# A change to a kernel

A Trainium2 kernel in raw Bass. Each change is traced through the code before it is run; then its result is given, and at the end why.

## The inputs

From the reference program:

~~~python
D_MODEL = 1024
BATCH = 1
SEQ = 512
DEPTH = 2
DEC_BATCH = 8
DEC_SEQ = 16
PAST_LEN = 512
CHUNK = 64
Q_BLOCK = 128
MIX_DIM = D_MODEL
D_FF = 2816
FFN_RES = 0.5
EPS = 1e-6
MLA_HEADS = 8
MLA_NOPE = 64
MLA_ROPE = 32
MLA_V = 64
MLA_Q_LORA = 256
MLA_KV_LORA = 128
ROPE_THETA = 10000.0
MLA_SCALE = (MLA_NOPE + MLA_ROPE) ** -0.5
ML_HEADS = 4
ML_DK = 64
ML_DV = 64
ML_CONV = 4
HG_HEADS = 4
HG_DK = 64
HG_DV = 64
SPLIT_SIZES = (MLA_Q_LORA, MLA_KV_LORA, MLA_ROPE,
               2 * ML_HEADS * ML_DK, ML_HEADS * ML_DV, ML_HEADS * ML_DV, ML_HEADS, ML_HEADS,
               HG_HEADS * HG_DK, HG_HEADS * HG_DK, HG_HEADS * HG_DV, HG_HEADS * HG_DV)
IN_DIM = sum(SPLIT_SIZES)
kernel_name = 'hybrid_stream_mla_mlstm_hgrn2_step'
~~~

The reference program's inputs, by name, type and shape:

~~~text
x_prompt: float32 [1, 512, 1024]
x_sample: float32 [8, 16, 1024]
cache_ckv: float32 [2, 8, 512, 128]
cache_kpe: float32 [2, 8, 512, 32]
state_mlstm_c: float32 [2, 8, 4, 64, 64]
state_mlstm_n: float32 [2, 8, 4, 64]
state_mlstm_m: float32 [2, 8, 4]
state_mlstm_conv: float32 [2, 8, 3, 512]
state_hgrn: float32 [2, 8, 4, 64, 64]
ln_gains: float32 [2, 6, 1024]
w_ffn_in: float32 [2, 2, 1024, 5632]
w_ffn_out: float32 [2, 2, 2816, 1024]
w_in: float32 [2, 1024, 2472]
w_out: float32 [2, 1024, 1024]
mla_q_norm: float32 [2, 256]
mla_kv_norm: float32 [2, 128]
mla_w_uq: float32 [2, 256, 768]
mla_w_uk: float32 [2, 128, 8, 64]
mla_w_uv: float32 [2, 128, 8, 64]
ml_conv_w: float32 [2, 4, 512]
ml_conv_b: float32 [2, 512]
ml_gate_bias: float32 [2, 2, 4]
hg_lb_raw: float32 [2, 256]
hg_norm: float32 [2, 64]
~~~

## The kernel

This version passes the check below. Parts that the changes do not touch are left out, as marked.

~~~python
from contextlib import ExitStack
import numpy as np
import concourse.bass as bass
from concourse import mybir
F32 = mybir.dt.float32
F32R = mybir.dt.float32r
U8 = mybir.dt.uint8
ACT = mybir.ActivationFunctionType
ALU = mybir.AluOpType
AX_X = mybir.AxisListType.X
P = 128
LAYERS, D, DFF = 2, 1024, 2816
TP, NSEQ, TS = 512, 8, 16
T = TP + NSEQ * TS
# ... lines 15 to 24 left out
MH, DK = 4, 64
# ... lines 26 to 44 left out
            k = n - (base + PART_AT[p] + tiles)
            if 0 <= k < DOWN:
                return k % DEEP
    return DEEP - 1 if n == WOUT + OUT_UNITS - 1 else n % 2
LOADED_BY = [buffer_of(n) for n in range(UNITS)]
LOADS = [LOADED_BY.count(b) for b in range(DEEP)]
LOAD_INC = 64
C_CQ, C_CKV, C_KPE, C_QK, C_V, C_O, C_I, C_F = 0, 256, 384, 416, 928, 1184, 1440, 1444
C_HQ, C_HF, C_HI, C_HG = 1448, 1704, 1960, 2216
PRE_ADD, POST_AT = KD - 1, (0, 11, 21, 32)
SWEPT = KD // 2
QUARTERS = KD // 2
BLK = QUARTERS * P
PRODUCTS = ((0, True), (2, True), (1, False), (0, False), (1, False), (3, True), (2, False))
LASTP = len(PRODUCTS) - 1
GROUPS = (slice(0, 1), slice(1, 3), slice(3, 5), slice(5, 6), slice(6, 7))
FREED_BY, FIRST_FREED = (0, 2, 4, 5), (4, 5, 7, 7, 7)
G_A11, G_S12, G_A12S3, G_A22, G_S4 = range(5)
STRASSEN = HT - PARTS[0]
COPY_P1, COPY_U2, COPY_U3 = range(3)
GATE_1, C22, C21 = range(3)
S1, S3, S2, S4_ = range(4)
XC_SUM, XC_LO4 = (0, 1, 4, 5), 2 * QUARTERS
SQ_PRE = {0: 0, 1: 20, 2: 40}
SQ_POST = {0: 8, 1: 28, 2: 48}
EVICT_AT = {0: 0, 1: 4, 2: 6}
HALF_AT = {0: 0, 1: 4, 2: 6}
FIRST_LAST = {0: FFN_UNITS - 1, 1: FFN1 - 1, 2: UNITS - 1}
HALVED = 5
PIECES = [(c, slice(h * (T // 2), (h + 1) * (T // 2))) for h in range(2) for c in range(HALVED)] + \
    [(c, slice(0, T)) for c in range(HALVED, KD)]
NPC, LATE = len(PIECES), 2
LEAD, LEAD_START = HALVED - 2, 8
X_ACT, X_DVE = 5, 3
X_PS, X_BANK = (1, 2, 4, 5, 6), (4, 6, 0, 4, 6)
SPLIT_PRE = {0: 0, 1: NPC, 2: 2 * NPC + KD}
SPLIT_MIX = 2 * NPC
G_LN, G_Q, G_KV, G_CW, G_CB, G_END = 0, 48, 50, 51, 67, 71
NB_COLS = G_END - G_Q
LEVELS = (64, 32, 16, 8, 4, 2, 1)
NLEV = len(LEVELS) + 1
LEVEL_STEPS = [(n, tuple(range(t, min(t + 2, PT_ if n < 3 else TILES))))
               for n in range(NLEV) for t in range(0, PT_ if n < 3 else TILES, 2)]
THIRD = (1, 4)
def shape_constants():
    inv = (10000.0 ** (-np.arange(0, ROPE, 2, dtype=np.float32) / ROPE)).astype(np.float32)
    pos = np.concatenate([np.arange(TP), np.tile(PAST + np.arange(TS), NSEQ)]).astype(np.float32)
    ang = inv[:, None] * pos[None, :]
    rope = np.concatenate([np.cos(ang)] * 2 + [-np.sin(ang), np.sin(ang)]).astype(np.float32)
    swap = np.zeros((P, P + ROPE), np.float32)
    for j in range(ROPE):
        swap[NOPE + (j + ROPE // 2) % ROPE, QK + j] = 1.0
        swap[[NOPE + j, QK + j], P + j] = 1.0
    s, t = np.arange(P)[:, None], np.arange(P)[None, :]
    causal = np.where(s <= t, 0.0, -FAR)
    streams = np.where((s <= t) & (s // TS == t // TS), 0.0, -FAR)
    masks = np.stack([causal, streams], axis=1).astype(np.float32)
    level = np.zeros((P, NLEV, P), np.float32)
    for n, h in enumerate(LEVELS):
        level[:, n] = (s // (2 * h) == t // (2 * h)) & (s % (2 * h) < h) & (t % (2 * h) >= h)
    level[:, NLEV - 1] = s == t
    starts = np.zeros(T, bool)
    starts[0:TP:P] = True
    starts[TP::TS] = True
    going = np.broadcast_to(1.0 - starts.astype(np.float32), (P, T))
    drop = np.zeros((MH, T), np.float32)
# ... lines 111 to 117 stand in the diff
    owner = (np.arange(P)[:, None] // TS == np.arange(NSEQ)[None, :]).astype(np.float32)
    return {"c_rope": rope, "c_swap": swap, "c_mask": masks, "c_level": level.astype(np.uint8),
            "c_going": np.ascontiguousarray(going), "c_drop": drop, "c_select": select, "c_pair": pair, "c_owner": owner,
            "c_ident": np.eye(P, dtype=np.float32), "c_ones": np.ones((P, P), np.float32)}
class Event:
    def __init__(self, sem, per_layer, credit=0):
        self.sem, self.per_layer, self.credit = sem, per_layer, credit
    def nth(self, l, k):
        return self.sem, l * self.per_layer + (k + 1 + self.credit)
class Step:
    def __init__(self, event, k):
        self.event, self.sem, self.k = event, event.sem, k
    def nth(self, l, k):
        return self.event.nth(l, self.k + k)
class Chain:
    def __init__(self, eng, sem):
        self.eng, self.sem, self.n = eng, sem, 0
    def link(self, ins):
        self.n += 1
        ins.then_inc(self.sem, 1)
        self.eng.wait_ge(self.sem, self.n)
def encoder(nc, A, O):
    ctx = ExitStack()
    ctx.enter_context(nc.allow_non_contiguous_dma(reason="single columns of small states and biases"))
    def tile(stack, name, shape, dt=F32):
        return stack.enter_context(nc.sbuf_tensor(name, shape, dt))
    def sem(name):
        return ctx.enter_context(nc.semaphore(name))
    def steps(name, n):
        whole = event(name, n)
        return [Step(whole, k) for k in range(n)]
    def event(name, per_layer, credit=0):
        return Event(sem(name), per_layer, credit)
    X = tile(ctx, "x", [P, KD, T])
    Y = tile(ctx, "y", [P, KD, T])
    s_w = ExitStack()
    RAW = tile(s_w, "raw", [P, 2, 2048])
    RAWF = RAW[:, :, :].rearrange("p j n -> p (j n)")
    RAWK = RAW[:, :, :].rearrange("p j (k n) -> p j k n", n=256)
    s_w.close()
    QKC = tile(ctx, "qkc", [P, 4, T])
    G3 = tile(ctx, "g3", [P, T])
    s_w = ExitStack()
    GOING = tile(s_w, "going", [MH, T])
    s_w.close()
    GT = tile(ctx, "gt", [P, TILES, P])
    CNT = tile(ctx, "cnt", [P, 4, NSEQ * 3])
    DGB = tile(ctx, "dgb", [P, 2, 12])
    M0 = tile(ctx, "m0", [MH, NSEQ])
    MPV = tile(ctx, "mpv", [MH, 12])
    GE = tile(ctx, "ge", [MH, 12])
    WIE = tile(ctx, "wie", [MH, 12])
    tile(ctx, "raw_rest", [P, 4096 - 6 * T - 96 - 2 * 12 - NSEQ - 36])
    s_w = ExitStack()
    W = tile(s_w, "w", [P, 2, KD, 2, 256], F32R)
    WH, WL = W[:, :, :, 0, :], W[:, :, :, 1, :]
    WF = W[:, :, :, :, :].rearrange("p j k s n -> p (j k s n)")
    s_w.close()
    s_w = ExitStack()
    WRAW = tile(s_w, "wraw", [P, KD, 2, 256])[:, :, 1, :]
    tile(s_w, "gap_s4", [P, 7 * 1024 - 4096])
    S4 = tile(s_w, "s4", [P, BLK])
    s_w.close()
    DD0 = tile(ctx, "dd0", [P, 2, T])
    QK0 = tile(ctx, "qk0", [P, 2, T])
    DD1 = tile(ctx, "dd1", [P, 2, T])
    LVL = tile(ctx, "lvl", [P, NLEV, P], U8)
    AT = tile(ctx, "at", [P, TILES, 2, 2, P])
# ... lines 186 to 191 stand in the diff
    ONES = tile(ctx, "ones", [P, P])
    PAR = tile(ctx, "par", [P, LAYERS * G_END + 2 * LAYERS])
    GBIAS = tile(ctx, "gbias", [36, LAYERS])
    HGN = tile(ctx, "hgn", [P, LAYERS, DK])
    HB = tile(ctx, "hb", [P, LAYERS, 6])
    COLS = tile(ctx, "cols", [P, TILES + 1])
    RT, EPSC = COLS[:, 0:TILES], COLS[:, TILES:TILES + 1]
    SPIN = tile(ctx, "spin", [P, 1], F32R)
    PS = ctx.enter_context(nc.psum_tensor("ps", [P, 8, 512], F32))
    SY, SX = UB[:, 0, :], UB[:, 1, :]
    END_X, END_Y = (0, 6, 0, 6, 0), (4, 6, 0, 4, 6)
    psf = PS[:, :, :].rearrange("p b n -> p (b n)")
    s_io = ExitStack()
    XIO = tile(s_io, "xio", [P, TILES, D])
    s_yg = ExitStack()
    YG = tile(s_yg, "yg", [P, KD, T])
    s_yg.close()
    s_io.close()
    s_xn = ExitStack()
    XH = tile(s_xn, "xh", [P, KD, T], F32R)
    XL = tile(s_xn, "xl", [P, KD, T], F32R)
    s_in = ExitStack()
    XIN = tile(s_in, "xin", [P, TILES, D])
    PROW = tile(s_in, "prow", [P, 2, P])
    HROW = tile(s_in, "hrow", [1, LAYERS * DK])
    LB = tile(s_in, "lb", [P, 4, 2])
    s_in.close()
    s_h = ExitStack()
    tile(s_h, "gap_t4", [P, HMAX * T + PARTS[0] * T])
    T4 = tile(s_h, "t4", [P, QUARTERS, HALF])
    s_h.close()
    s_h = ExitStack()
    tile(s_h, "gap_nw", [P, 2 * HMAX * T])
    NW = tile(s_h, "nw", [P, 2, KD, 2, 256], F32R)
    NH, NL = NW[:, :, :, 0, :], NW[:, :, :, 1, :]
    s_h.close()
    s_h = ExitStack()
    HH = tile(s_h, "hh", [P, HMAX, T], F32R)
    HL = tile(s_h, "hl", [P, HMAX, T], F32R)
    TC = tile(s_h, "tc", [P, 2, 3, QUARTERS, HALF], F32R)
    SB = tile(s_h, "sb", [P, 2, BLK])
    s_h.close()
    s_hg, s_vo, s_ml, s_mla = ExitStack(), ExitStack(), ExitStack(), ExitStack()
    HI = tile(s_hg, "hi", [P, TILES, MH, DK])
    HGG = tile(s_hg, "hgg", [P, TILES, MH, DK])
    s_im = ExitStack()
    CSS = tile(s_im, "css", [P, 2, NSEQ, 2 * AUG])
    CST = tile(s_im, "cst", [P, 2, 2 * AUG])
    s_im.close()
    HQ = tile(s_hg, "hq", [P, 2, T])
    HF = tile(s_hg, "hf", [P, 2, T])
    VA = tile(s_vo, "va", [P, TILES, MH, AUG])
    OG = tile(s_vo, "og", [P, TILES, MH * DK])
    EXTP = tile(s_ml, "extp", [P, 4, TP + 3])
    EXTS = tile(s_ml, "exts", [P, 4, NSEQ, TS + 3])
    MISC = tile(s_ml, "misc", [P, T])
    CQ = tile(s_mla, "cq", [P, 2, T])
    CKVT = tile(s_mla, "ckvt", [P, T])
    KPER = tile(s_mla, "kper", [P, T])
    WUQ = tile(s_mla, "wuq", [P, 2, H, P])
    WUK = tile(s_mla, "wuk", [P, H, NOPE])
    WUV = tile(s_mla, "wuv", [P, H * 64])
    s_mla.close()
    tile(s_ml, "gap_oo", [P, 16])
    VMSK = tile(s_ml, "vmsk", [P, NSEQ, MH * AUG])
    MASKR = tile(s_ml, "maskr", [P, 2, P], F32R)
# ... lines 258 to 263 stand in the diff
    SS = tile(s_ml, "ss", [P, 2, NSEQ, P])
    s_ml.close()
    s_ho = ExitStack()
    QE = tile(s_ho, "qe", [P, 2, T])
    KDF = tile(s_ho, "kdf", [P, 2, T])
    ST = tile(s_ho, "st", [P, 2, P])
    OO = tile(s_ho, "oo", [P, 2, MH, DK])
    s_ho.close()
    s_ho = ExitStack()
    WRAW3 = tile(s_ho, "wraw3", [P, KD, 256])[:, :, :]
    s_ho.close()
    s_vo.close()
    s_hg.close()
    s_xn.close()
    s_w = ExitStack()
    QLAT = tile(s_w, "qlat", [P, NSEQ, H, TS])
    QPE = tile(s_w, "qpe", [P, NSEQ, H, TS])
    CTOK = tile(s_w, "ctok", [P, TILES, KVL])
    s_p = ExitStack()
    WUKT = tile(s_p, "wukt", [NOPE, H, P])
    QT = tile(s_p, "qt", [P, 2, T])
    KT = tile(s_p, "kt", [P, 2, TP])
    VM = tile(s_p, "vm", [P, PT_, H * 64])
    PB = tile(s_p, "pb", [P, 2, TP])
    PTB = tile(s_p, "ptb", [P, 2, TP])
    s_p.close()
    CC2 = tile(s_w, "cc2", [P, 2, 4, KVL])
    CK2 = tile(s_w, "ck2", [P, 2, 4, ROPE])
    CT = tile(s_w, "ct", [P, 2, PAST])
    SP = tile(s_w, "sp", [P, 2, PAST + TS])
    PNEW = tile(s_w, "pnew", [P, NSEQ, P])
    SPT = tile(s_w, "spt", [P, 2, T])
    OLAT = tile(s_w, "olat", [P, H, P])
    KN = tile(s_w, "kn", [ROPE, P])
    tile(s_w, "gap_mx", [P, 608])
    MX = tile(s_w, "mx", [P, 4, 4])
    SUMS = tile(s_w, "sums", [P, 2, PT_, 2])
    RS = tile(s_w, "rs", [P, PT_, 2])
    s_w.close()
    ROPET, SWAP, PAIR, KPT = UB[NOPE:P, 0, :], UB[0:QK, 1, 0:P], UB[NOPE:P, 1, P:P + ROPE], GB
    TAP = MISC[:, :]
    SC, DROP = PB[0:NSEQ * 3, 0, :], KPER[0:MH, :]
    s_w = ExitStack()
    QG = tile(s_w, "qg", [P, 2, T])
    DARG = tile(s_w, "darg", [P, MH, P])
    WT = tile(s_w, "wt", [P, 2, MH, P])
    KW = tile(s_w, "kw", [P, 2, MH, DK])
    HM = tile(s_w, "hm", [P, 2, MH * DK])
    OSQ = tile(s_w, "osq", [P, MH, DK])
    KDT = tile(s_w, "kdt", [P, 2, MH * DK])
    DEN = tile(s_w, "den", [P, 2, MH])
    ORM = tile(s_w, "orm", [P, 2, MH])
    tile(s_w, "gap_xl", [P, 7168 - 4624])
    QM = tile(s_w, "qm", [P, 2, 2, P])
    IM = tile(s_w, "im", [P, NSEQ, MH * DK])
    QM2 = tile(s_w, "qm2", [P, 2, 2, P])
    s_w.close()
    y45 = Y[:, 4:6, :].rearrange("p c t -> p (c t)")
    CC = [y45[:, b * 512:(b + 1) * 512].rearrange("p (k c) -> p k c", k=4) for b in range(2)] + \
        [CC2[:, b, :, :] for b in range(2)]
    CK = [y45[:, 1024 + b * P:1024 + (b + 1) * P].rearrange("p (k c) -> p k c", k=4) for b in range(2)] + \
        [CK2[:, b, :, :] for b in range(2)]
    DD, QKL = (DD0, DD1), (QK0, QK1)
    AT_HALF = TILES * 2
    ATB = AT[:, :, :, :, :].rearrange("p t e g q -> p (t e g) q")
    PTA = ATB[:, AT_HALF:2 * AT_HALF, :]
    BC, KK = HF, Y[:, 6:8, :]
# ... lines 331 to 390 left out
    gab_sb, gd_sb = steps("gates_dve", 2)
# ... lines 392 to 479 left out
    def _(sp):
# ... lines 481 to 525 left out
        def mixers(l):
# ... lines 527 to 537 left out
            bring(ml_in, SEL[:, :, :], A["c_select"])
# ... lines 539 to 589 left out
    def _(pe):
# ... lines 591 to 1062 left out
                if i == 0 and h % 2 and h + 1 < H:
                    pair_keys(l, h // 2 + 1)
                if i == 2 and h + 2 < H:
                    head_queries(l, h + 2, 0)
                if i == 3 and h + 1 < H:
                    head_latents(l, h + 1)
                if n + 1 < NT:
                    attend_transpose(l, n + 1)
                if n % 8 == 2 and n > 8:
                    pair_rows(l, n // 8 - 1)
                if n == NT - 3:
                    gate_columns(l)
                if n == NT - 1:
                    pe.wait_ge(*gt_sb.nth(l, 0))
                    stream_keys(l, 0)
                    stream_rope_keys(l, 0)
                if h % 2:
                    attend_values(l, n)
            pair_rows(l, H // 2 - 1)
            pe.wait_ge(*exp_sb.nth(l, NT - 1))
            held(pe)
            spin(PS[:, 4, :], 2)
            pe.wait_ge(*kn_sb.nth(l, 0))
            pe.wait_ge(*pn_zero.nth(l, 1))
            stream_scores(l, 0)
            pe.wait_ge(*o_sb.nth(l, H // 2 - 1))
            level_step(l, 0)
            stream_keys(l, 1)
            stream_rope_keys(l, 1)
            level_step(l, 1)
            stream_transpose(l, 0)
            stream_scores(l, 1)
            level_step(l, 2)
            m = 3
            for b in range(NSEQ):
                if b + 2 < NSEQ:
                    stream_keys(l, b + 2)
                    stream_rope_keys(l, b + 2)
                level_step(l, m)
                if b + 1 < NSEQ:
                    stream_transpose(l, b + 1)
                if b + 2 < NSEQ:
                    stream_scores(l, b + 2)
                if b == NSEQ - 1:
                    stream_values(l, b)
                level_step(l, m + 1)
                if b < NSEQ - 1:
                    stream_values(l, b)
                m += 2
                if b in THIRD:
                    level_step(l, m)
                    m += 1
            pe.wait_ge(*ol_sb.nth(l, NSEQ - 1))
            for h in range(H):
                row = 64 * (h % 2)
                mm = pe.matmul(PS[row:row + 64, 3, (h // 2) * P:(h // 2 + 1) * P], WUV[:, h * 64:(h + 1) * 64],
                               OLAT[:, h, :], start=True, stop=True)
            mm.then_inc(uo_ps.sem, 1)
            pe.wait_ge(*lv_sb.nth(l, NLV - 1))
        def recurrent(l):
            def front(t):
                cut = slice(t * P, (t + 1) * P)
                if t:
                    pe.wait_ge(*wexp_sb.nth(l, t - 1))
                else:
                    pe.wait_ge(*mr_sb.nth(l, 0))
# ... lines 1129 to 1135 stand in the diff
                    pe.wait_ge(*csilu_sb.nth(l, 1))
                    pe.wait_ge(*spt_sb.nth(l, NSEQ - 1))
                else:
                    pe.wait_ge(*wt_sb.nth(l, t - 1))
                    pe.wait_ge(*kw_sb.nth(l, t - 1))
                    if t >= 2:
                        pe.wait_ge(*qg_sb.nth(l, t - 2))
                for h in range(MH):
                    rows = slice(64 * (h % 2), 64 * (h % 2) + 64)
                    pe.matmul(PS[:, 1 + h % 2, h // 2 * P:h // 2 * P + P], QKC[rows, 2 + h // 2, cut],
                              QKC[rows, h // 2, cut], start=True, stop=True)
                for g in range(2):
                    pe.transpose(PS[:, 1, 256 + g * P:256 + (g + 1) * P], QKC[:, 2 + g, cut], IDENT[:, :])
                    if t:
                        pe.matmul(PS[:, 2, 256 + g * P:256 + (g + 1) * P], SELG[:, g, :], UB[:, 0, cut],
                                  start=True, stop=True)
                if t:
                    pe.wait_ge(*kdt_sb.nth(l, t - 1))
                else:
                    pe.wait_ge(*kd_sb.nth(l, 1))
                    pe.wait_ge(*mla_done.nth(l, 0))
                for g in range(2):
                    mm = pe.transpose(PS[:, 3, g * P:(g + 1) * P], KDF[:, g, cut], IDENT[:, :])
                mm.then_inc(mk_ps.sem, 1)
            def mlstm_out(t):
                cut = slice(t * P, (t + 1) * P)
                if t:
                    pe.wait_ge(*hm_sb.nth(l, t - 1))
                    pe.wait_ge(*qg_sb.nth(l, t - 1))
                if 0 < t < PT_:
                    pe.wait_ge(*cst_sb.nth(l, t - 1))
                    for g in range(2):
                        pe.matmul(PS[:, 5, g * 130:(g + 1) * 130], QG[:, g, cut], CST[:, g, :],
                                  start=g == 0, stop=False, skip_group_check=True)
                if t == PT_:
                    pe.wait_ge(*qm_sb.nth(l, 0))
                    pe.wait_ge(ml_st, 16 + (l + 1) * 128)
                    for i in range(4):
                        own = slice(32 * i, 32 * i + 32)
                        for g in range(2):
                            for b in range(2):
                                pe.matmul(PS[own, 5, g * 130:(g + 1) * 130], QM[:, g, b, own], CSS[:, g, 2 * i + b, :],
                                          start=g == 0 and b == 0, stop=False, skip_group_check=True)
                pe.wait_ge(*wt_sb.nth(l, t))
                for h in range(MH):
                    mm = pe.matmul(PS[:, 5, h * AUG:(h + 1) * AUG], WT[:, t % 2, h, :], VA[:, t, h, :],
                                   start=t == 0 and h == 0, stop=True, skip_group_check=True)
                mm.then_inc(mo_ps.sem, 1)
            def mlstm_update(t):
                pe.wait_ge(*kw_sb.nth(l, t))
                if t:
                    pe.wait_ge(*cst_sb.nth(l, t - 1))
                kw = KW[:, t % 2, :, :].rearrange("p h d -> p (h d)")
                for g in range(2):
                    mm = pe.matmul(PS[:, 6, g * 130:(g + 1) * 130], kw[:, g * P:(g + 1) * P],
                                   VA[:, t, 2 * g:2 * g + 2, :], start=True, stop=True)
                mm.then_inc(upd_ps.sem, 1)
            def sample_mlstm_update():
                pe.wait_ge(*kw_sb.nth(l, PT_))
                pe.wait_ge(*kdt_sb.nth(l, PT_))
                pe.wait_ge(*msk_sb.nth(l, 0))
                kw = KW[:, PT_ % 2, :, :].rearrange("p h d -> p (h d)")
                for h in range(MH):
                    row = 64 * (h % 2)
                    for k in range(2):
                        mm = pe.matmul(PS[row:row + 64, 2 * (h // 2) + k, 0:4 * AUG], kw[:, h * DK:(h + 1) * DK],
# ... lines 1202 to 1306 left out
    def _(act):
        chain = Chain(act, act_chain)
        def run(out, in_, func, **kw):
            return nc.scalar.activation(out, in_, func, **kw)
# ... lines 1311 to 1423 left out
        def high_h(l, j, k, done):
            act.wait_ge(*done)
            run(HH[:, k, :], UB[:, j, :], ACT.Copy).then_inc(hh_ready.sem, 1)
# ... lines 1427 to 1448 left out
        def strassen_up(l, f, p, base):
# ... lines 1450 to 1454 left out
            for q in range(n):
# ... lines 1456 to 1476 left out
                run(UB[:, j, N1], b, ACT.Copy).then_inc(pc_sb.sem, 1)
# ... lines 1478 to 1593 left out
        def mla(l):
# ... lines 1595 to 1647 left out
            def gates_exp():
                act.wait_ge(*gd_sb.nth(l, 0))
# ... lines 1650 to 1652 left out
                run(WIE[:, 0:PT_], UB[0:MH, 0, ENDS_P], ACT.Exp)
                chain.link(run(WIE[:, PT_:12], UB[0:MH, 0, ENDS_S], ACT.Exp))
                run(UB[0:MH, 0, :], UB[0:MH, 0, :], ACT.Exp).then_inc(ge_sb.sem, 1)
# ... lines 1656 to 1678 left out
            transposed(0)
            for n in range(NT):
                h, i = divmod(n, PT_)
                if i == 1 and h + 1 < H:
                    head_queries(h + 1, 1)
                if i == 0 and h:
                    latent_queries(h)
                if n + 1 < NT:
                    transposed(n + 1)
                if n % 8 == 2 and n > 8:
                    pair_rows(n // 8 - 1)
                if n + 2 < NT:
                    probabilities(n + 2)
                if i == 0 and h % 2 and h + 1 < H:
                    head_keys(h + 1)
                if i == 2:
                    if h + 2 < H:
                        head_queries(h + 2, 0)
                    if h % 2 and h + 2 < H:
                        head_keys(h + 2)
                if n in (0, 3, 13, 21):
                    decays(l, (0, 3, 13, 21).index(n))
                if n == 1:
                    gates_in()
                if n == 4:
                    gates_log()
                if n in (2, 5, 6, 8):
                    first_tap((2, 5, 6, 8).index(n))
                if n == 17:
                    gates_exp()
                if n == NT - 3:
                    gate_columns()
            def stream_keys(b):
                act.wait_ge(*ct_ps.nth(l, b))
                if b >= 2:
                    act.wait_ge(*ss_ps.nth(l, b - 2))
                run(CT[:, b % 2, :], PS[:, 0, :], ACT.Copy)
                run(KPT[0:ROPE, b % 2, 0:PAST], PS[0:ROPE, 1, :], ACT.Copy).then_inc(ct_sb.sem, 1)
            def stream_exp(b):
                act.wait_ge(*snm_sb.nth(l, b))
                if b >= 2:
                    act.wait_ge(*spt_ps.nth(l, b - 2))
                run(SP[:, b % 2, :], psf[:, 4 * 512:4 * 512 + PAST + TS], ACT.Exp,
                    bias=MX[:, b % 2, 1:2], accum_out=MX[:, b % 2, 2:3]).then_inc(sexp_sb.sem, 1)
            def stream_transposed(b):
                act.wait_ge(*spt_ps.nth(l, b))
                if b >= 2:
                    act.wait_ge(*spv_ps.nth(l, b - 2))
                run(SPT[:, b % 2, :], psf[:, 1024:1024 + T], ACT.Copy).then_inc(spt_sb.sem, 1)
            act.wait_ge(stored, l * (16 * LAYER_STORES) + 16 * 6)
            stream_keys(0)
            run(KN[:, :], KPER[NOPE:QK, TP:T], ACT.Copy).then_inc(kn_sb.sem, 1)
            pair_rows(H // 2 - 1)
            stream_exp(0)
            stream_keys(1)
            stream_transposed(0)
            stream_exp(1)
            for b in range(NSEQ):
                if b + 2 < NSEQ:
                    stream_keys(b + 2)
                if 1 <= b <= 3:
                    decays(l, b + 3)
                if b + 1 < NSEQ:
                    stream_transposed(b + 1)
                if b + 2 < NSEQ:
                    stream_exp(b + 2)
# ... lines 1745 to 1750 stand in the diff
                    run(QE[:, :, :], BC[:, :, :], ACT.Exp)
                if b == 5:
                    act.wait_ge(*kd_sb.nth(l, 0))
                    run(KDF[:, :, :], KDF[:, :, :], ACT.Exp)
                    run(EBL[:, :, 0:PT_], BC[:, :, ENDS_P], ACT.Exp)
                    run(EBL[:, :, PT_:12], BC[:, :, ENDS_S], ACT.Exp).then_inc(qe_sb.sem, 1)
            act.wait_ge(drained, unit(l, PROJ, 0, 9) + 3)
            run(HGG[:, :, :, :], HGG[:, :, :, :], ACT.Silu).then_inc(proj_sb.sem, 1)
            for k in range(2):
                run(QKC[:, k:4:2, :], QKC[:, k:4:2, :], ACT.Silu).then_inc(csilu_sb.sem, 1)
            logarithms()
            act.wait_ge(*uo_ps.nth(l, 0))
            run(Y[:, 0:4, TP:T], PS[:, 3, :].rearrange("p (c t) -> p c t", t=P), ACT.Copy).then_inc(mla_done.sem, 1)
        def decays(l, n):
            act.wait_ge(*hd_sb.nth(l, n))
            w = TP if n < 3 else T
            run(DD[n % 2][:, :, 0:w], DD[n % 2][:, :, 0:w], ACT.Exp).then_inc(he_sb.sem, 1)
        def recurrent(l):
            def weights(t):
                act.wait_ge(*nb_ps.nth(l, t))
                if t:
                    act.wait_ge(*wt_sb.nth(l, t - 1))
                for h in range(MH):
                    ins = run(DARG[:, h, :], PS[:, 0, h * P:(h + 1) * P], ACT.Exp, bias=GT[:, t, h:h + 1])
                ins.then_inc(wexp_sb.sem, 1)
            def keys(t):
                act.wait_ge(*mk_ps.nth(l, t))
                if t >= 2:
                    act.wait_ge(*ho_ps.nth(l, t - 2))
                run(KDT[:, t % 2, :], PS[:, 3, 0:256], ACT.Copy).then_inc(kdt_sb.sem, 1)
            def inverse_rms(t):
                act.wait_ge(*ho_ps.nth(l, t))
                run(OSQ[:, :, :].rearrange("p h v -> p (h v)"), HOUT, ACT.Square).then_inc(hsq_sb.sem, 1)
                act.wait_ge(*hrs_sb.nth(l, t))
                chain.link(run(ORM[:, 1, :], ORM[:, 0, :], ACT.Ln, bias=EPSC[:, 0:1], scale=1.0 / DK))
                run(ORM[:, 1, :], ORM[:, 1, :], ACT.Exp, scale=-0.5).then_inc(hr_sb.sem, 1)
            def outputs(t):
                act.wait_ge(*ot2_ps.nth(l, t))
                run(Y[:, 4:8, t * P:(t + 1) * P], PS[:, 7, :].rearrange("p (c t) -> p c t", t=P),
                    ACT.Copy).then_inc(ot2_sb.sem, 1)
            for t in range(2):
                weights(t)
                keys(t)
            for t in range(PT_):
                inverse_rms(t)
                if t + 2 < TILES:
                    weights(t + 2)
                    keys(t + 2)
                if t:
                    outputs(t - 1)
                if t == 1:
                    act.wait_ge(*arrived(l, WOUT))
                    run(WH[:, 0, :, :], WRAW, ACT.Copy).then_inc(hi_ready, 1)
            act.wait_ge(*qm_sb.nth(l, 0))
            act.wait_ge(*mo_ps.nth(l, PT_ - 1))
            high_of_y(l, 0)
            act.wait_ge(*mo_ps.nth(l, PT_))
            for g in range(2):
                for b in range(NSEQ):
                    ins = run(CSS[:, g, b, :], CSS[:, g, b, :], ACT.Copy, scale=DGB[:, g, PT_ + b:PT_ + b + 1])
            ins.then_inc(cd_sb.sem, 1)
            inverse_rms(PT_)
            outputs(PT_ - 1)
            high_of_y(l, 1)
            act.wait_ge(*mo_ps.nth(l, PT_))
            act.wait_ge(*csu_ps.nth(l, 0))
# ... lines 1817 to 1885 left out
    def _(dve):
        chain = Chain(dve, dve_chain)
        V = nc.vector
        def split_lo(l, base, i, j):
            dve.wait_ge(hi_ready, unit(l, base, i, j) + 1)
            j = j % 2
            V.tensor_tensor(WL[:, j, :, :], RAWK[:, j, :, :], WH[:, j, :, :].bitcast(F32), ALU.subtract)\
                .then_inc(lo_ready, 1)
        def split_first_lo(l, base, j):
            dve.wait_ge(hi_ready, unit(l, base, 0, j) + 1)
            V.tensor_tensor(NL[:, j, :, :], RAWK[:, j, :, :], NH[:, j, :, :].bitcast(F32), ALU.subtract)\
                .then_inc(lo_ready, 1)
        def split_last_out_lo(l):
            dve.wait_ge(hi_ready, unit(l, WOUT, 0, 3) + 1)
            V.tensor_tensor(WL[:, 1, :, :], WRAW3, WH[:, 1, :, :].bitcast(F32), ALU.subtract).then_inc(lo_ready, 1)
        def split_lo_d(l, base, k, n):
            dve.wait_ge(hi_ready, unit(l, base, 0, k) + 1)
            hi, lo = down_w(k, n)
            V.tensor_tensor(lo, down_raw(k, n), hi.bitcast(F32), ALU.subtract).then_inc(lo_ready, 1)
        def group_lo(l, at, q, g, n):
# ... lines 1906 to 1910 left out
            V.tensor_tensor(lo, group_raw(n, q % 2), hi.bitcast(F32), ALU.subtract)\
                .then_inc(lo_ready if n == G_A22 else pl_sb.sem, 1)
        def block_sum(l, at, q, g, n):
# ... lines 1914 to 1925 left out
            out, in0, in1, op = {S1: (s1, a21, a22, ALU.add), S3: (a21, a11, a21, ALU.subtract),
                                 S2: (s2, s1, a11, ALU.subtract), S4_: (S4[:, :], a12, s2, ALU.subtract)}[n]
            V.tensor_tensor(out, in0, in1, op).then_inc(ss_sb.sem, 1)
        def gated(l, j, h):
            dve.wait_ge(*silu_ready.nth(l, h))
            V.tensor_tensor(UB[:, j, :], GB[:, j, :], UB[:, j, :], ALU.mult).then_inc(h_ready.sem, 1)
        def strassen_up(l, f, p, base):
# ... lines 1933 to 1942 left out
            for q in range(n):
# ... lines 1944 to 1967 left out
                V.tensor_tensor(UB[:, j, N2], c, UB[:, j, N1], ALU.add).then_inc(pu_sb.sem, 1)
                dve.wait_ge(*pd_ps.nth(l, LASTP * g + 5))
                V.tensor_tensor(UB[:, j, N1], d, UB[:, j, N1], ALU.add).then_inc(pu_sb.sem, 1)
# ... lines 1971 to 1980 left out
        def combined(l, f, c):
            t, x2, g2, z = T123[c % 2], X[:, QUARTERS + c, :], gain(l, 32 * f + QUARTERS + c), Y[:, c, :]
            dve.wait_ge(*xc_act.nth(l, f * n_x + c))
            V.scalar_tensor_tensor(out=t[:, 2, :], in0=x2[:, N2], scalar=g2, in1=z[:, N2], op0=ALU.mult, op1=ALU.subtract)
            chain.link(V.tensor_tensor(t[:, 0, :], z[:, N2], z[:, N1], ALU.subtract))
            chain.link(V.scalar_tensor_tensor(out=t[:, 1, :], in0=x2[:, N2], scalar=g2, in1=t[:, 0, :],
                                              op0=ALU.mult, op1=ALU.subtract))
            V.scalar_tensor_tensor(out=T4[:, c, :], in0=x2[:, N1], scalar=g2, in1=t[:, 1, :],
                                   op0=ALU.mult, op1=ALU.subtract).then_inc(xc_dve.sem, 1)
        def combined_lo(l, f, c):
            dve.wait_ge(*xc_act.nth(l, f * n_x + QUARTERS + c))
            V.tensor_tensor(TC[:, 1, :, c, :], T123[c % 2], TC[:, 0, :, c, :].bitcast(F32), ALU.subtract)\
                .then_inc(xc_dve.sem, 1)
        def fourth_lo(l, f):
            dve.wait_ge(*xc_act.nth(l, f * n_x + 2 * QUARTERS))
            V.tensor_tensor(XL[:, 0:QUARTERS, N2], T4[:, :, :], XH[:, 0:QUARTERS, N2].bitcast(F32), ALU.subtract)\
                .then_inc(xc_dve.sem, 1)
        def plain_up(l, f, base):
            n, h0 = PARTS[0], f * HT
            for k in range(n):
                j, u = k % 2, unit(l, base, 0, k)
                up = two(UB[:, j, :]), PS[:, 4 * j + 2:4 * j + 4, 0:HALF]
# ... lines 2003 to 2083 left out
        def lo_of_x(l, pre, n):
            c, cut = PIECES[n]
            dve.wait_ge(*xh_ready.nth(l, SPLIT_PRE[pre] + n))
            V.scalar_tensor_tensor(out=XL[:, c, cut], in0=X[:, c, cut], scalar=gain(l, 16 * pre + c),
                                   in1=XH[:, c, cut].bitcast(F32), op0=ALU.mult, op1=ALU.subtract)\
# ... lines 2089 to 2174 left out
        def hgrn_log_sigmoids(l):
            dve.wait_ge(*zl_sb.nth(l, 0))
            chain.link(V.scalar_tensor_tensor(out=ZL, in0=HF[:, :, :], scalar=0.0, in1=ZA,
                                              op0=ALU.min, op1=ALU.subtract))
            V.tensor_tensor(KK, ZL, HF[:, :, :], ALU.subtract).then_inc(zs_sb.sem, 1)
        def hgrn_difference(l):
# ... lines 2181 to 2184 left out
            for g in range(2):
                ins = V.tensor_scalar(ZE[:, g, :], ZL[:, g, :], HB[:, l, g:g + 1], None, ALU.subtract)
# ... lines 2187 to 2204 left out
        def rotated_keys(l):
# ... lines 2206 to 2211 left out
            chain.link(V.tensor_tensor(KPER[R_, :], MISC[R_, :], UB[R_, 0, :], ALU.mult))
            for h in range(2):
                cut = slice(h * HALF, (h + 1) * HALF)
                ins = V.tensor_tensor(MISC[R_, cut], PS[S_, 3 + 4 * h, 0:HALF], UB[S_, 0, cut], ALU.mult)
# ... lines 2216 to 2275 left out
        def mla(l):
# ... lines 2277 to 2292 left out
                dve.wait_ge(*exp_sb.nth(l, 8 * pair + 7))
                V.reciprocal(RS[:, :, :], SUMS[:, pair % 2, :, :]).then_inc(rs_sb.sem, 1)
            def pair_output(pair):
                dve.wait_ge(*pv_ps.nth(l, PT_ * pair + PT_ - 1))
                dve.wait_ge(*rb_sb.nth(l, pair))
                V.tensor_tensor(Y[:, pair, 0:TP], PS[:, 6, :], Y[:, pair, 0:TP], ALU.mult).then_inc(o_sb.sem, 1)
            def level(m):
                n, tiles = LEVEL_STEPS[m]
                if m == 0:
                    dve.wait_ge(level_in, 16 + (l + 1) * 64)
                    dve.wait_ge(*ml_zero.nth(l, 2))
                else:
                    dve.wait_ge(*lv_sb.nth(l, m - 1))
                dve.wait_ge(*lv_ps.nth(l, m))
                held(dve)
                for i, t in enumerate(tiles):
                    out = AT[:, t, :, :, :].rearrange("p e g t -> p (e g) t")
                    mask = LVL[:, n, :].unsqueeze(1).broadcast_to([P, MH, P])
                    new = psf[:, 6 * 512:8 * 512].rearrange("p (a t) -> p a t", t=256)
                    if n < NLEV - 1:
                        w = 2 * LEVELS[n]
                        out = out.rearrange("p a (n q) -> p a n q", q=w)[:, :, :, w // 2:w]
                        mask = mask.rearrange("p a (n q) -> p a n q", q=w)[:, :, :, w // 2:w]
                        new = new[:, :, i * (P // 2):(i + 1) * (P // 2)].rearrange("p a (n q) -> p a n q", q=w // 2)
                    else:
                        new = new[:, :, i * P:(i + 1) * P]
                    ins = V.copy_predicated(out, mask, new)
                ins.then_inc(lv_sb.sem, 1)
            zf, ab = R[0:MH, :], GB[0:MH, 1, :]
            lf, bc, a2, li, a = UB[0:MH, 0, :], UB[0:MH, 1, :], UB[0:MH, 0, :], GB[0:MH, 0, :], G3[0:MH, :]
            g, mt = R[0:MH, :], GB[0:MH, 0, :]
            def gate_magnitude():
                dve.wait_ge(*ga_sb.nth(l, 0))
                V.scalar_tensor_tensor(out=ab, in0=zf, scalar=-1.0, in1=zf, op0=ALU.mult, op1=ALU.max)\
                    .then_inc(gab_sb.sem, 1)
            def gate_forget():
                dve.wait_ge(*gl_sb.nth(l, 0))
                dve.wait_ge(level_in, 16 + (l + 1) * 64)
                chain.link(V.scalar_tensor_tensor(out=lf, in0=zf, scalar=0.0, in1=ab, op0=ALU.min,
                                                  op1=ALU.subtract))
            def gate_sums():
                chain.link(V.tensor_tensor_scan(bc, GOING[:, :], lf, 0.0, ALU.mult, ALU.add))
            def gate_sources():
                dve.wait_ge(*ml_zero.nth(l, 0))
                chain.link(V.tensor_tensor(a, li, bc, ALU.subtract))
                V.tensor_copy(a2, a)
            def gate_starts():
                dve.wait_ge(hg_in, 16 + l * 80 + 16)
                V.tensor_copy(DROP[:, P:TP:P], UB[0:MH, 1, P - 1:TP - 1:P])
                V.memset(MPV[:, 0:1], 0.0)
                chain.link(V.tensor_copy(MPV[:, PT_:12], M0[:, :]))
                chain.link(V.tensor_tensor(UB[0:MH, 0, TP:T:TS], G3[0:MH, TP:T:TS], M0[:, :], ALU.max))
            def gate_maxima():
                chain.link(V.tensor_tensor_scan(g, DROP, a2, 0.0, ALU.add, ALU.max))
            def gate_ends():
                V.tensor_copy(GE[:, 0:PT_], R[0:MH, ENDS_P])
                V.tensor_copy(GE[:, PT_:12], R[0:MH, ENDS_S])
                chain.link(V.tensor_tensor(mt, bc, g, ALU.add))
                chain.link(V.tensor_copy(MPV[:, 1:PT_], GB[0:MH, 0, P - 1:TP - 1:P]))
            GATE_CUTS = ((slice(0, TP), 0, PT_, P), (slice(TP, T), PT_, 12, TS))
            def gate_starts_exponents():
                for cut, n0, n1, w in GATE_CUTS:
                    rows = lambda ap: ap.rearrange("h (n t) -> h n t", t=w)
                    V.tensor_tensor(rows(UB[0:MH, 0, cut]), spread(MPV[:, n0:n1], w), rows(R[0:MH, cut]), ALU.subtract)
            def gate_ends_exponents():
                for cut, n0, n1, w in GATE_CUTS:
# ... lines 2359 to 2365 stand in the diff
                .then_inc(cnt_sb.sem, 1)
            for t in range(PT_):
                dve.wait_ge(*v_ps.nth(l, t))
                V.tensor_copy(VM[:, t, :], PS[:, 3 + t, :]).then_inc(v_sb.sem, 1)
            dve.wait_ge(*cs_ps.nth(l, 0))
            held(dve)
            V.tensor_copy(EXTS[:, :, :, 0:3],
                          PS[:, 7, 0:96].rearrange("p (c b r) -> p c b r", c=4, r=3)).then_inc(ext_sb.sem, 1)
            for n in range(NT):
                if n in (4, 6):
                    scaled(l, n // 2 - 2)
                if n == 5:
                    gate_magnitude()
                if n == 8:
                    gate_forget()
                if n == 9:
                    gate_sums()
                if n == 10:
                    gate_sources()
                if n == 11:
                    gate_starts()
                if n == 12:
                    gate_maxima()
                if n == 13:
                    gate_ends()
                if n == 14:
                    gate_starts_exponents()
                if n == 15:
                    gate_ends_exponents()
                if n == 16:
                    gate_negative()
                if n % PT_ == PT_ - 1 and n // PT_ + 1 < H:
                    rotated(n // PT_ + 1, 1)
                maximum(n)
                if n % PT_ == 0 and n // PT_ + 1 < H:
                    rotated(n // PT_ + 1, 0)
                if n % 8 == 1 and n > 8:
                    inverse_sums(n // 8 - 1)
                if n % 8 == 4 and n > 8:
                    pair_output(n // 8 - 1)
                if n == 2:
                    V.memset(KPT[ROPE:64, :, 0:PAST], 0.0)
                    V.memset(KPT[64:P, :, 0:PAST], 0.0)
            inverse_sums(H // 2 - 1)
            pair_output(H // 2 - 1)
            def stream_maximum(b):
                dve.wait_ge(*ss_ps.nth(l, b))
                V.reduce_max(MX[:, b % 2, 1:2], psf[:, 4 * 512:4 * 512 + PAST + TS], AX_X, negate=True)\
                    .then_inc(snm_sb.sem, 1)
            def stream_output(b):
                dve.wait_ge(*spv_ps.nth(l, b))
                V.tensor_copy(OLAT[:, :, b * TS:(b + 1) * TS],
                              latent_out().rearrange("p (h t) -> p h t", t=TS)).then_inc(ol_sb.sem, 1)
            dve.wait_ge(*pn_zero.nth(l, 2))
            def stream_normalise(b):
                dve.wait_ge(*sexp_sb.nth(l, b))
                chain.link(V.reciprocal(MX[:, b % 2, 3:4], MX[:, b % 2, 2:3]))
                V.tensor_scalar(PNEW[:, b, b * TS:(b + 1) * TS], SP[:, b % 2, PAST:PAST + TS], MX[:, b % 2, 3:4],
                                None, ALU.mult)
                V.tensor_scalar(SP[:, b % 2, 0:PAST], SP[:, b % 2, 0:PAST], MX[:, b % 2, 3:4], None, ALU.mult)\
                    .then_inc(sp_sb.sem, 1)
            stream_maximum(0)
            level(0)
            stream_normalise(0)
            level(1)
            stream_maximum(1)
# ... lines 2432 to 2467 left out
        def recurrent(l):
# ... lines 2469 to 2544 left out
            V.tensor_tensor(WL[:, 0, :, :], WRAW, WH[:, 0, :, :].bitcast(F32), ALU.subtract).then_inc(lo_ready, 1)
# ... lines 2546 to 2556 left out
        def low_of_y(l, c):
            dve.wait_ge(*xh_ready.nth(l, SPLIT_MIX + c))
            V.tensor_tensor(XL[:, c, :], Y[:, c, :], XH[:, c, :].bitcast(F32), ALU.subtract)\
# ... lines 2560 to 2610 left out
        V.tensor_tensor(LB[:, 0, :], PAR[:, b0 + 2:b0 + 4], PAR[:, b0:b0 + 2], ALU.subtract).then_inc(dve_setup, 1)
# ... lines 2612 to 2617 left out
        V.scalar_tensor_tensor(out=HB[:, 1, 0:4].rearrange("p (a b) -> p a b", b=2), in0=LB[:, 0:2, :], scalar=0.0,
                               in1=LB[:, 2:4, :], op0=ALU.min, op1=ALU.subtract).then_inc(dve_setup, 1)
# ... lines 2620 to 2634 left out
    def _(pool):
        chain = Chain(pool, pool_chain)
        G = nc.gpsimd
        def low_h(l, j, h, k):
            pool.wait_ge(*hh_ready.nth(l, h))
            held(pool)
            G.tensor_tensor(HL[:, k, :], UB[:, j, :], HH[:, k, :].bitcast(F32), ALU.subtract).then_inc(hl_ready.sem, 1)
# ... lines 2642 to 2672 left out
        def mla(l):
# ... lines 2674 to 2681 left out
            load(mla_in, UB[:, 1, 0:P + ROPE], A["c_swap"])
# ... lines 2683 to 2739 left out
            pool.wait_ge(*gd_sb.nth(l, 0))
# ... lines 2741 to 2760 left out
            for cut, w in ((slice(0, TP), P), (slice(TP, T), TS)):
                b = BC[:, :, cut].rearrange("p g (n t) -> p g n t", t=w)
                ins = G.tensor_tensor(KDF[:, :, cut].rearrange("p g (n t) -> p g n t", t=w),
                                      b[..., w - 1:w].broadcast_to(list(b.shape)), b, ALU.subtract)
# ... lines 2765 to 2781 left out
        def distances(l, n):
# ... lines 2783 to 2788 left out
            G.tensor_tensor(left(DD[n % 2]), ref, lb, ALU.subtract)
            G.tensor_tensor(right(DD[n % 2]), rb, ref, ALU.subtract).then_inc(hd_sb.sem, 1)
# ... lines 2791 to 2836 left out
    ctx.close()
# ... lines 2838 to 2864 left out
~~~

## The check

Each version is built for the chip and then run in the instruction-level simulator with its race detector on. The run must end, and the outputs must be finite and agree with the reference within bounds. A version can fail by a data race, a semaphore race, a deadlock, NaN or inf, wrong values, a read of memory that it has not written, or a refusal by the build. The simulator fills memory that was never written with NaN and refuses most reads of bytes that still belong to an earlier tile. The race detector takes semaphore waits and drains, with what follows from them, as order. Queue order serves between TensorE's matmuls and transposes, except in the row-tile case below; on another engine it does not order a compute instruction's write after an earlier compute instruction's read, whatever the distance. It also counts as data races, when nothing orders them, two engines on one PSUM bank and 32-partition quadrant, reads included; two matmuls from different row tiles of one tiling mode into one bank and quadrant; and two Pool instructions in which different Q7 cores both read or both write the same 16 partitions, the cores being counted from each operand's start partition. A wait on an engine's compute instruction covers its earlier compute instructions. Most reads of SBUF or PSUM bytes last written under another tensor's name are refused, padding included.

## Change 1, to the kernel above

~~~diff
--- before.py
+++ after.py
@@ -111,7 +111,7 @@
     drop[:, TP::TS] = -FAR
     select = np.zeros((P, MH, P), np.float32)
     for h in range(MH):
-        select[h, h] = 1.0
+        select[[h, 32 + h], h] = 1.0
     pair = np.zeros((P, 2, P), np.float32)
     for h in range(MH):
         pair[h, h // 2, 64 * (h % 2):64 * (h % 2) + 64] = 1.0
@@ -186,6 +186,10 @@
     QK1 = tile(ctx, "qk1", [P, 2, T])
     SELG = tile(ctx, "selg", [P, 2, P])
     GB = tile(ctx, "gb", [P, 2, T])
+    s_w = ExitStack()
+    tile(s_w, "gap_nbr", [P, T])
+    NBR = tile(s_w, "nbr", [P, T], F32R)
+    s_w.close()
     UB = tile(ctx, "ub", [P, 2, T])
     R = tile(ctx, "r", [P, T])
     IDENT = tile(ctx, "ident", [P, P])
@@ -258,6 +262,9 @@
     IDR = tile(s_ml, "idr", [P, P], F32R)
     tile(s_ml, "gap_kper", [P, 80])
     MASK = tile(s_ml, "mask", [P, 2, P])
+    s_sel = ExitStack()
+    SELR = tile(s_sel, "selr", [P, MH, P], F32R)
+    s_sel.close()
     SEL = tile(s_ml, "sel", [P, MH, P])
     OWN = tile(s_ml, "own", [P, NSEQ])
     EBL = tile(s_ml, "ebl", [P, 2, 12])
@@ -1129,7 +1136,7 @@
                 mask = MASKR[:, t // PT_, :].unsqueeze(1).broadcast_to([P, MH, P])
                 pe.matmul(PS[:, 0, :], IDR[:, :], mask, start=True, stop=False, skip_group_check=True)
                 for h in range(MH):
-                    mm = pe.matmul(PS[:, 0, h * P:(h + 1) * P], SEL[:, h, :], UB[:, 1, cut],
+                    mm = pe.matmul(PS[:, 0, h * P:(h + 1) * P], SELR[:, h, :], NBR[:, cut],
                                    start=False, stop=True, skip_group_check=True)
                 mm.then_inc(nb_ps.sem, 1)
                 if t == 0:
@@ -1745,6 +1752,7 @@
                 if b == 0:
                     act.wait_ge(ml_in, 16 + (l + 1) * 64)
                     run(MASKR[:, :, :], MASK[:, :, :], ACT.Copy)
+                    run(SELR[:, :, :], SEL[:, :, :], ACT.Copy)
                     run(IDR[:, :], IDENT[:, :], ACT.Copy).then_inc(mr_sb.sem, 1)
                 if b == 4:
                     act.wait_ge(*conv_sb.nth(l, 1))
@@ -2359,7 +2367,9 @@
                     rows = lambda ap: ap.rearrange("h (n t) -> h n t", t=w)
                     V.tensor_tensor(rows(GB[0:MH, 1, cut]), rows(G3[0:MH, cut]), spread(GE[:, n0:n1], w), ALU.subtract)
             def gate_negative():
-                V.tensor_scalar(UB[0:MH, 1, :], g, -1.0, None, ALU.mult).then_inc(gd_sb.sem, 1)
+                chain.link(V.tensor_scalar(NBR[0:MH, :], g, -1.0, None, ALU.mult))
+                V.scalar_tensor_tensor(out=NBR[32:32 + MH, :], in0=g, scalar=-1.0, in1=NBR[0:MH, :].bitcast(F32),
+                                       op0=ALU.mult, op1=ALU.subtract).then_inc(gd_sb.sem, 1)
             for half in range(2):
                 rotated(0, half)
             V.tensor_copy(CNT[:, :, :].rearrange("p c (b r) -> p c b r", r=3), EXTS[:, :, :, TS:TS + 3])\
~~~

### Trace

1. The diff, hunk by hunk.
   - `shape_constants`: `select` gains a second row of ones per head, at partition 32 + h.
   - Allocation: `gap_nbr` [P, T] and `NBR` [P, T] F32R are placed after `GB` and released before `UB` [P, 2, T].
   - Allocation: `SELR` [P, MH, P] F32R is placed after `MASK` and released before `SEL`.
   - PE `front(t)`, bank 0: the operands change from `SEL[:, h, :]`, `UB[:, 1, cut]` to `SELR[:, h, :]`, `NBR[:, cut]`.
   - ACT, at b == 0: one more copy, `SEL` to `SELR`, ahead of the `IDR` copy that raises `mr_sb`.
   - DVE `gate_negative`: a linked write of `NBR[0:MH, :]`, then the residual into `NBR[32:32 + MH, :]`, which raises `gd_sb`.

2. Constant. For h = 0..3 the index `[[h, 32 + h], h]` sets select[0,0], select[32,0] up to select[3,3], select[35,3] to ones across the last axis of 128. The contraction then yields NBR[h] + NBR[32 + h] for every output row. The shape stays [P, MH, P], so `bring(ml_in, SEL[:, :, :], A["c_select"])` carries the same size. This part is sound.

3. Addresses. T = 512 + 8·16 = 640. `gap_nbr` takes 640·4 = 2560 bytes, and `NBR` the next 2560. Once `s_w` closes, `UB` starts where the gap started, so `UB[:, 0, :]` lies on the gap and `UB[:, 1, :]` lies on `NBR`, byte for byte. No space is added. `SELR` is 4·128·4 = 2048 bytes and `SEL` then takes the same 2048 bytes.

4. `SELR` ownership. Is every byte of `SELR[:, h, :]` written under that name before PE reads it? `run(SELR[:, :, :], SEL[:, :, :], ACT.Copy)` covers all 128 partitions and all four heads. It follows `act.wait_ge(ml_in, 16 + (l + 1) * 64)`, so the load has landed. It is an in-place copy with identical access patterns, and zeros and ones are exact after the conversion. PE at t = 0 executes `pe.wait_ge(*mr_sb.nth(l, 0))`; that increment sits on the later `IDR` copy, and a wait on an engine's compute instruction covers its earlier compute instructions. In layer 1 the load rewrites `SEL` and the copy converts it again. No fault arises here from the printed lines.

5. DVE arithmetic and legality. `g` is `R[0:MH, :]`. The first write stores the F32R form of -g in partitions 0..3. `chain.link` adds one increment and waits for it, so the second instruction reads completed data. That one computes g·(-1) - NBR[0:4], the residual. Both SBUF inputs start at partition 0, hence in the same quadrant as the Trainium skill's VectorE page advises, and the output starts at 32. Each of those operands has four partitions. `gd_sb` still gets one increment from this function, and it now also covers the first write because the second waits for it. Counts are unchanged.

6. Earlier contents of partitions 0..3 of this row. `bc` is `UB[0:MH, 1, :]`, written by the scan at n = 9, read by `gate_sources` at n = 10, by `gate_starts` at n = 11 and by the `mt` add in `gate_ends` at n = 13. `gate_negative` runs at n = 16. Does a later reader use the old name? `gates_exp` at n = 17 touches `UB[0:MH, 0, ...]` only, and `SELG` is paired with `UB[:, 0, cut]`. The views `PAIR` and `KPT` stay off partitions 0..35 of `UB[:, 1]`. `SWAP` is `UB[0:QK, 1, 0:P]`, but the lines that read it on PE are left out, so which of its rows they use is not decided here.

7. The PE read of `NBR`. `front(0)` has cut = 0:128 and reads `NBR[:, 0:128]`: all 128 partitions, since both operands are sliced with `:` in the partition dimension. `front(2)` reads columns 256:384, and the last trip, t = 4, reads 512:640, again on every partition. Which of these bytes were written as `NBR`? The name is new, so any writer of it must appear in the diff. There are exactly two: `NBR[0:MH, :]`, partitions 0..3, and `NBR[32:32 + MH, :]`, partitions 32..35. Partitions 4..31 and 36..127, 120 of the 128, have no writer under this name.

8. What lies in those partitions? The printed Pool load `load(mla_in, UB[:, 1, 0:P + ROPE], A["c_swap"])` writes all 128 partitions of columns 0:160 under the name `UB`, in the same layer, before the mixer work. So for t = 0, partition 4, column 0 was last written as `UB`, and is now read as `NBR`. The former operand `UB[:, 1, cut]` read those same bytes under their own name, multiplied by zero rows of `SEL`, which was accepted. Renaming the operand removes that agreement.

9. Could the zero rows of the selector excuse the read? They only cancel finite values in the product; the read itself covers all 128 partitions, and a byte that belongs to another tensor is refused regardless of its weight. Could a left-out line fill `NBR`? An unchanged line cannot name a tensor that did not exist before. Could the F32R copy of the selector restrict the rows? No: `SELR[:, h, :]` is 128 partitions too. The suspicion holds through to the failure.

10. Remaining points. Both matmul operands are F32R, as are `IDR` and `MASKR` in the same group, so the dtypes agree. `start=True` on the mask matmul and the accumulating four are unchanged. The write-after-read on bank 0 still rests on `wexp_sb`. The order from DVE's `NBR` write to PE rests on waits partly left out, but the same position held the former `UB` write.

11. Weighing. The ownership fault does not depend on scheduling: the first selector matmul of `front(0)` in layer 0 reads partitions 4..31 under a name never written there. A possible `SWAP` read problem would be of the same class. The forecast is a refused read of bytes that still belong to `UB`.

Verdict before the run: it reads memory that it has not written, or goes out of bounds (chance of passing: 4 in 100).

### Result

The version read memory that it had not written, or went out of bounds.

~~~text
RuntimeError: Attempt to read data for sbuf tensor nbr (id: 33) accessed memory that's potentially conflicting with
  - ub (line 143, 
~~~

## Trying a fix

Steps 7 and 8 found it: `nbr (id: 33)` is the moving operand, `ub` the owner of its unwritten rows, created at the message's line 143, where the text is cut. One repair is to give rows 4 to 31 to `NBR` and read only rows 0 to 35, sparing `SWAP`'s rows 64 and up.

~~~diff
--- before.py
+++ after.py
@@ -1137,5 +1137,5 @@
                 pe.matmul(PS[:, 0, :], IDR[:, :], mask, start=True, stop=False, skip_group_check=True)
                 for h in range(MH):
-                    mm = pe.matmul(PS[:, 0, h * P:(h + 1) * P], SELR[:, h, :], NBR[:, cut],
+                    mm = pe.matmul(PS[:, 0, h * P:(h + 1) * P], SELR[0:32 + MH, h, :], NBR[0:32 + MH, cut],
                                    start=False, stop=True, skip_group_check=True)
                 mm.then_inc(nb_ps.sem, 1)
@@ -2368,4 +2368,5 @@
                     V.tensor_tensor(rows(GB[0:MH, 1, cut]), rows(G3[0:MH, cut]), spread(GE[:, n0:n1], w), ALU.subtract)
             def gate_negative():
+                chain.link(V.tensor_scalar(NBR[0:32 + MH, :], UB[0:32 + MH, 1, :], 0.0, None, ALU.mult))
                 chain.link(V.tensor_scalar(NBR[0:MH, :], g, -1.0, None, ALU.mult))
                 V.scalar_tensor_tensor(out=NBR[32:32 + MH, :], in0=g, scalar=-1.0, in1=NBR[0:MH, :].bitcast(F32),
~~~

The linked fill turns the finite old `UB` bytes of rows 0 to 35 into zeros under the new name, so the 36-row matmuls read only written bytes, and rows 4 to 31 add nothing. Space and `gd_sb` counts stay. Risks are a left-out reader of rows 4 to 35 of `UB[:, 1, :]`, and accumulation by 36-row matmuls after a 128-row one in bank 0. Passing is likelier than not. Chance of passing: 72 in 100.

The patched version passed the check.

The run confirms that writing rows 0 to 35 and reading only those cures the fault in the simulator; the patched version was not run on a chip. The change is kept whole, at the price of one more linked DVE step. That `UB` was written and finite there beyond column 160, and had no later reader, was guessed from left-out lines; the pass bears it out. The fill leaves `SWAP`'s rows 64 and up alone but overwrites columns 0 to 127 of its rows 0 to 35, and the lines that read `SWAP` on PE are left out. Neither hunk was tried alone.

## Why change 1 failed

The rule that decides comes from the check: most reads of bytes last written under another tensor's name are refused, here a matmul operand's, whatever weight they carry. Before the change `UB[:, 1, cut]` read the same rows under their own name. The residual, the only other reader of the new name, takes rows that DVE has just written.

On a chip the faulty version was not run. The extra rows meet zero rows of `SELR`, and the code passed with the same stale rows against zero rows of `SEL`, so finite leftovers add nothing: only the checker objects.

The trace in hindsight. The forecast was right. Step 7 decided it by listing the two writers of `NBR` against a read of every partition; its count of 120 unwritten partitions holds (28 + 92). Step 9 rightly refused the excuse of the zero selector rows. Step 6 left the PE reads of `SWAP` open and step 10 left open some waits between DVE and PE, both on left-out lines; the patched version keeps that layout and those waits and passed, which settles them for the simulator only. Step 11's "possible `SWAP` read problem" did not show in the patched version.

To carry over. When an operand moves to a new tensor name laid over an old one, compare the partitions and columns the instruction reads with those last written under the new name; in a matmul, zero rows in the other operand do not excuse the rest.
